# A change to a kernel

A Trainium2 kernel in raw Bass. Each change is traced through the code before it is run; then its result is given, and at the end why.

## The inputs

From the reference program:

~~~python
D_MODEL = 1024
BATCH = 1
SEQ = 256
DEPTH = 2
GRID_W = 64
CTX_LEN = 256
HEAD_DIM = 64
MIX_WIDTH = 1024
N_MOD = 9
FFN_HIDDEN = 2816
NORM_EPS = 1e-6
FOURIER_GROUPS = 4
FOURIER_WIDTH = FOURIER_GROUPS * HEAD_DIM
GLA_HEADS = 6
GLA_DK = 64
GLA_DV = 128
GLA_GATE_RANK = 16
GLA_TAU = 16.0
GLA_CHUNK = 64
CONV_GROUPS = 4
CONV_WIDTH = CONV_GROUPS * HEAD_DIM
CONV_TAPS = 3
DIFF_HEADS = 6
DIFF_DV = 2 * HEAD_DIM
Q_BLOCK = 128
ROPE_THETA = 10000.0
ROPE_AXIS_DIM = HEAD_DIM // 2
N_EVEN = (DEPTH + 1) // 2
N_ODD = DEPTH // 2
EVEN_SPLITS = (FOURIER_WIDTH, GLA_HEADS * GLA_DK, GLA_HEADS * GLA_DK, GLA_HEADS * GLA_DV, GLA_HEADS * GLA_DV, GLA_GATE_RANK, GLA_GATE_RANK)
EVEN_IN = sum(EVEN_SPLITS)
ODD_SPLITS = (CONV_WIDTH, CONV_WIDTH, CONV_WIDTH, DIFF_HEADS * 2 * HEAD_DIM, DIFF_HEADS * 2 * HEAD_DIM, DIFF_HEADS * DIFF_DV)
ODD_IN = sum(ODD_SPLITS)
N_MIXERS = 2
RET_QK_DIM = 256
RET_HEADS = D_MODEL // RET_QK_DIM
RET_V_DIM = 2 * RET_QK_DIM
RET_CHUNK = 128
def setup_inputs(seed=0):
    out = dict(first_inputs(seed))
    for name, value in second_inputs(seed + 1).items():
        if name != "x":
            out[name + "_2"] = value
    return out
def setup_inputs(seed=0):
    import zlib
    import numpy as np
    out = dict(_drawn_inputs(seed))
    spreads = {}
    factors = {'ada_b': 2.928,
     'norm_ffn1': 4.454,
     'norm_ffn2': 4.954,
     'gla_gate_b': 6.765,
     'gla_norm': 5.666,
     'conv_b': 187.438,
     'lambda_q1': 8.0,
     'lambda_k1': 8.0,
     'lambda_q2': 3.47,
     'diff_norm': 25.463,
     'rel_bias_2': 5.267}
    for name, (base, spread) in spreads.items():
        noise = np.random.default_rng([zlib.crc32(name.encode()), seed]).standard_normal(out[name].shape)
        drawn = base * np.exp(spread * noise) if base else spread * noise
        out[name] = jnp.asarray(drawn.astype(out[name].dtype))
    for name, factor in factors.items():
        out[name] = (out[name] * factor).astype(out[name].dtype)
    return out
~~~

## The kernel

This version passes the check below. Parts that the changes do not touch are left out, as marked.

~~~python
import math
from contextlib import ExitStack
import numpy as np
import concourse.bass as bass
from concourse import mybir
P = 128
F32 = mybir.dt.float32
F32R = mybir.dt.float32r
ALU = mybir.AluOpType
ACT = mybir.ActivationFunctionType
AX = mybir.AxisListType.X
D = 1024
KC = D // P
T = 256
# ... lines 15 to 26 left out
ATT_HEADS, ATT_GROUPS = 16, 3
# ... lines 28 to 42 left out
XN, MID, TEMPS, WORK = 0, 32768, 90496, 106880
# ... lines 44 to 51 left out
    def then_inc(self, signal, *events):
        signal.value += signal.step
        for event in events:
            assert self.ins is None or signal.at[event] == signal.value, (signal.name, event)
            assert self.ins is not None or event not in signal.at, (signal.name, event)
            signal.at[event] = signal.value
        if self.ins is not None:
            self.ins.then_inc(signal.sem, signal.step)
class Engine:
# ... lines 61 to 65 left out
    def wait_ge(self, signal, event):
        if self.eng is None:
            return
        n = signal.at[event]
        if n > self.waited.get(signal.name, 0):
            self.eng.wait_ge(signal.sem, n)
            self.waited[signal.name] = n
# ... lines 73 to 76 left out
    def activation(self, out, in_, func, scale=1.0, bias=0.0, accum=None):
        if accum is None:
            return Issued(self.eng and self.eng.activation(out, in_, func, bias=bias, scale=scale))
        return Issued(self.eng and self.eng.activation(out, in_, func, bias=bias, scale=scale, accum_out=accum))
    def tensor_tensor(self, out, a, b, op):
        return Issued(self.eng and self.eng.tensor_tensor(out, a, b, op))
# ... lines 83 to 100 left out
    def bank(self, name, signal, event, hold=False, of=None):
        if of is not None:
            b = of[self.turns.get(of, 0) % len(of)]
            self.turns[of] = self.turns.get(of, 0) + 1
        else:
            while self.turn in self.holds:
                self.turn = (self.turn + 1) % 8
            b = self.turn
            self.turn = (b + 1) % 8
        if hold:
            self.holds.add(b)
        if b in self.used:
            self.wait_ge(*self.used[b])
        self.used[b] = (signal, event)
        self.k.bank_at[name] = b
        return self.k.psum[b]
# ... lines 117 to 120 left out
        self.tag, self.hi, self.lo = tag, hi, lo
# ... lines 122 to 130 left out
    def place(self, name, at, shape, dtype=F32):
        key = (name, at)
        if key not in self.placed:
            self.placed[key] = self.nc.alloc_sbuf_tensor_at(name, shape, dtype, offset=self.work + at)
        return self.placed[key]
    def out_of(self, name):
        return self.psum[self.bank_at[name]]
# ... lines 138 to 179 left out
def act_split(e, name, ahead=2):
    k = e.k
    end = min(k.units[name].turn + ahead + 1, len(k.split))
    while e.splits < end:
# ... lines 184 to 187 left out
        e.activation(u.hi_flat, u.raw_flat, ACT.Copy).then_inc(k.w_hi, u.index)
# ... lines 189 to 204 left out
def project(e, u, c, x, n, bank, ks=range(KC), k0=0, start=True, stop=True):
# ... lines 206 to 210 left out
def project_first(e, us, x, n, names, taken, aside={}, order=range(KC)):
    banks, k0, kn = [e.bank(names[i], *taken[i]) for i in range(4)], order[0], order[-1]
# ... lines 213 to 238 left out
def pe_pair(e, u, x, n, names, taken):
    for q in range(2):
        bank = e.bank(names[q], *taken[q])
# ... lines 242 to 265 left out
    bank = e.bank(("ada", part), k.scalar, ("ada", part), hold=True) if c == 0 else k.out_of(("ada", part))
# ... lines 267 to 285 left out
    bank = e.bank(("fold", part), k.vector, ("mod", part))
# ... lines 287 to 300 left out
def act_rows(e, part):
    k = e.k
    e.wait_ge(k.product, rows_free(part))
    e.activation(k.ada_rows[:, rows_buffer(part), :], k.out_of(("ada", part))[:, 0:256], ACT.Copy).then_inc(
# ... lines 305 to 350 left out
        bank = e.bank(("ada", part), k.scalar, ("ada", part), hold=True) if h == 0 else k.out_of(("ada", part))
# ... lines 352 to 437 left out
def pe_rows(e, ncol, outs):
    k = e.k
    for c in range(ncol):
        e.wait_ge(k.vector, ("diag", e.diags))
        e.matmul(outs[c], k.ones[:, :], k.diag[:, e.diags % 4, :], True, True).then_inc(k.product, ("row", e.diags))
# ... lines 443 to 448 left out
def dve_diags(e, name, ncol):
# ... lines 450 to 453 left out
    for c in range(ncol):
        if e.diags >= 4:
            e.wait_ge(k.product, ("row", e.diags - 4))
        e.tensor_scalar(k.diag[:, e.diags % 4, :], k.ident[:, :], k.rs2[:, c:c + 1], ALU.mult).then_inc(
            k.vector, ("diag", e.diags))
# ... lines 459 to 461 left out
    bank = e.bank("spare", None, None)
# ... lines 463 to 465 left out
def pe_rms_rows(e, nid, n, taken):
# ... lines 467 to 483 left out
    rows = e.bank(("rows", nid), *taken, hold=True)
# ... lines 485 to 557 left out
    bank = k.out_of(name)
# ... lines 559 to 568 left out
    bank = k.out_of(name)
# ... lines 570 to 594 left out
def pe_ffn(e, f, w_in, w_out, x, n, between, gate):
    k, e.ada_owed = e.k, True
    for half, (j0, jn) in enumerate(HALVES):
        for j in range(j0, j0 + jn, 2):
            names = [in_name(f, j, base, q) for base in range(2) for q in range(2)]
            taken = [(k.scalar, (f, "silu", j, q)) for q in range(2)] + [(k.vector, (f, "gated", j, q)) for q in range(2)]
            if j == 0 and f == "a0":
                pass
            elif j == 0:
                us = [take(e, (f, "in", j, base), w_in, 0, KC, base * FFN, 256) for base in range(2)]
                project_first(e, us, x, n, names, taken)
            else:
                for base in range(2):
                    u = take(e, (f, "in", j, base), w_in, 0, KC, base * FFN + j * P, 256)
                    pe_pair(e, u, x, n, names[2 * base:2 * base + 2], taken[2 * base:2 * base + 2])
# ... lines 610 to 623 left out
def act_ffn(e, f, n, between, gate, after):
# ... lines 625 to 630 left out
    def hid_hi(half, j0, j, q):
# ... lines 632 to 635 left out
        e.activation(hid.hi[:, j - j0 + q, 0:n], k.tmp[:, q, 0:n], ACT.Copy).then_inc(k.scalar, (hid.tag, "hi", j - j0 + q))
# ... lines 637 to 690 left out
def pe_tiles(e, s, w, cols, x, n, taken, between, aside={}, order=range(KC)):
    names = [(s, c, q) for c in cols for q in range(2)]
    us = [take(e, (s, c), w, 0, KC, c, 256) for c in cols[0:2]]
    project_first(e, us, x, n, names[0:4], [taken(i) for i in range(4)], aside, order)
    between(e)
    for a, c in enumerate(cols[2:], 2):
        u = take(e, (s, c), w, 0, KC, c, 256)
        pe_pair(e, u, x, n, names[2 * a:2 * a + 2], [taken(2 * a), taken(2 * a + 1)])
# ... lines 699 to 743 left out
    bank = e.bank(("mean", which), k.vector, ("centred", which, KC - 2))
# ... lines 745 to 765 left out
def act_layer_norm(e, which, split=True):
# ... lines 767 to 783 left out
def dve_layer_norm(e, which, split=True):
# ... lines 785 to 818 left out
class Even:
    def __init__(self, k):
# ... lines 821 to 830 left out
        self.seg = k.diag[:, :, :].rearrange("p a b -> p (a b)")
# ... lines 832 to 834 left out
        self.att = [two[:, 0, :, :], two[:, 1, :, :], self.kd[:, 1, :, :]]
# ... lines 836 to 852 left out
EVEN_OUT, EVEN_HEADS = (0, 1, 2, 3), (4, 5, 6, 7)
# ... lines 854 to 875 left out
    bank = e.bank("even_g", k.scalar, "zg")
# ... lines 877 to 905 left out
        bank = e.bank(("gates", m, d), k.vector, ("biased", m, d))
# ... lines 907 to 910 left out
    bank = e.bank(("four_d", c), k.scalar, ("four_y", c))
# ... lines 912 to 927 left out
        bank = e.bank(("keys", m, d), k.scalar, ("ksn", m, d))
# ... lines 929 to 954 left out
def pe_pair_outputs(e, t, m):
    k = e.k
    banks = [e.bank(("gla", 2 * m + hl), k.vector, ("normed", "gla", 2 * m + hl), of=EVEN_HEADS) for hl in range(2)]
    for d in range(2):
        e.wait_ge(k.pooled, ("kept", m, d))
        for tb in range(4):
            for hl, par in ((0, 0), (0, 1), (1, 0), (1, 1)):
                ps = slice(64 * par, 64 * par + 64)
                mm = e.matmul(banks[hl][t.half(hl, par), tb * P:(tb + 1) * P],
                              t.att[m][ps, d, (4 * hl + tb) * 64:(4 * hl + tb + 1) * 64],
# ... lines 965 to 978 left out
def pe_pair_turn(e, t, m):
    k = e.k
    for hd in (2 * m, 2 * m + 1):
        bank = e.bank(("gla_turn", hd), k.vector, ("gla_y", hd), of=EVEN_HEADS)
# ... lines 983 to 986 left out
def pe_even_out(e):
# ... lines 988 to 990 left out
    taken = lambda i: (k.vector, ("h", s, 1, i), False, EVEN_OUT if i < 4 else None)
    pe_tiles(e, s, k.io["mix_w_out"][0], MIX_COLS, t.out, 2 * T, taken, pe_ada_step,
               {2: lambda e: [pe_pair_turn(e, t, m) for m in range(2)], 4: lambda e: pe_pair_outputs(e, t, 2),
                6: lambda e: pe_pair_turn(e, t, 2)})
def act_even(e):
    k, n = e.k, 2 * T
    t = Even(k)
    def qk(i, name):
        e.wait_ge(k.product, name)
        dst = t.qd[:, i, 1, :] if i < 3 else t.kd[:, i - 3, 1, :]
        e.activation(dst, k.out_of(name)[:, :], ACT.Copy, scale=GLA_DK ** -0.5 if i < 3 else 1.0).then_inc(k.scalar, ("qk", i))
# ... lines 1002 to 1004 left out
    e.activation(t.zg[96:128, :], k.out_of("even_g")[96:128, :], ACT.Copy).then_inc(k.scalar, "zg")
# ... lines 1006 to 1060 left out
def act_keys(e, t, m):
    k = e.k
    for d in range(2):
        e.wait_ge(k.product, ("keys", m, d))
        e.activation(t.ks[:, m, d, :], k.out_of(("keys", m, d))[:, :], ACT.Copy).then_inc(k.scalar, ("ksn", m, d))
def act_fourier(e, t, c):
    k = e.k
    for s in range(2):
# ... lines 1069 to 1072 left out
        e.activation(t.fa[:, s, :], k.out_of(("four_t", i))[:, :], ACT.Copy).then_inc(k.scalar, ("four_a", i))
    e.wait_ge(k.product, ("four_d", 2 * c + 1))
    e.activation(t.out.hi[:, c, :], k.out_of(("four_d", c))[:, :], ACT.Copy).then_inc(k.scalar, (("mix", 0), "hi", c))
    e.activation(t.fy[:, c, :], k.out_of(("four_d", c))[:, :], ACT.Copy).then_inc(k.scalar, ("four_y", c))
# ... lines 1077 to 1088 left out
def act_high(e, t, m):
    k = e.k
    for hd in (2 * m, 2 * m + 1):
        e.wait_ge(k.vector, ("gla_y", hd))
        e.activation(t.out.hi[:, 2 + hd, :], t.r[:, hd, :], ACT.Copy).then_inc(k.scalar, (("mix", 0), "hi", 2 + hd))
# ... lines 1094 to 1173 left out
def dve_inside(e, t, m):
# ... lines 1175 to 1178 left out
    for d in range(2):
        a = t.att[m][:, d, :].rearrange("p (a b) -> p a b", b=GLA_CHUNK)
# ... lines 1181 to 1232 left out
def pool_even(e):
# ... lines 1234 to 1244 left out
    for m in range(3):
        for d in range(2):
            a = t.att[m][:, d, :].rearrange("p (a b) -> p a b", b=GLA_CHUNK)
# ... lines 1248 to 1252 left out
    bank = e.bank(("rope", tag, i), k.vector, ("rope_sin", tag, i))
# ... lines 1254 to 1294 left out
ODD_OUT, ODD_CHUNKS = (4, 5, 6, 7), (2, 3, 4, 5, 6, 7, 0, 1)
# ... lines 1296 to 1304 left out
def pe_odd(e, x):
# ... lines 1306 to 1323 left out
        bank = e.bank((s, col, j), k.scalar, ("raw", "odd", i))
# ... lines 1325 to 1329 left out
    for b in range(12):
# ... lines 1331 to 1334 left out
        bank = e.bank(("odd_v", c, tb), k.vector, ("odd_v", c, tb), of=ODD_V)
# ... lines 1336 to 1359 left out
def pe_odd_out(e):
    k, s = e.k, ("mix", 1)
    e.ada_owed = True
    taken = lambda i: (k.vector, ("h", s, 1, i), False, ODD_OUT if i < 4 else None)
    pe_tiles(e, s, k.io["mix_w_out"][1], MIX_COLS, Odd(k).out, T, taken, pe_ada_step, order=ODD_CHUNKS)
def pe_diff_scores(e, t, i):
    k = e.k
    hd, qb = ODD_JOBS[i]
    banks = [e.bank(("diff", i, s), k.scalar, ("diff_exp", i, s), of=ODD_SCORES) for s in range(2)]
# ... lines 1369 to 1373 left out
def pe_diff_turn(e, t, i):
    k = e.k
    bank = e.bank(("diff_turn", i), k.scalar, ("aT", i), of=ODD_TURN)
# ... lines 1377 to 1380 left out
def pe_diff_values(e, t, i):
# ... lines 1382 to 1384 left out
    bank = e.bank(("diff_o", g), k.vector, ("diff_normed", 4 * g + 3), of=ODD_SUM) if at == 0 else k.out_of(("diff_o", g))
# ... lines 1386 to 1390 left out
def pe_diff_features(e, t, g):
    k = e.k
    bank = e.bank(("diff_f", g), k.vector, (("mix", 1), "lo", 3 + 2 * g), of=ODD_SCORES)
# ... lines 1394 to 1397 left out
def act_odd(e):
    k = e.k
    t = Odd(k)
    def z(i, name):
        e.wait_ge(k.product, name)
        e.activation(t.z3[:, i // 2, i % 2, :], k.out_of(name)[:, 0:T], ACT.Copy).then_inc(k.scalar, ("z", i))
    act_split(e, odd_unit(0)[0])
    for i in range(12):
# ... lines 1406 to 1411 left out
        bank = k.out_of((*name, j))
# ... lines 1413 to 1415 left out
        if i >= 6:
            e.activation(t.k[:, i - 6, T:2 * T], bank[:, T:2 * T], ACT.Copy).then_inc(k.scalar, ("k_ctx", i - 6))
        e.activation(t.raw[:, i % 4, :], bank[:, 0:T], ACT.Copy).then_inc(k.scalar, ("raw", "odd", i))
# ... lines 1419 to 1427 left out
    def turned(i):
# ... lines 1429 to 1431 left out
        e.activation(t.aT[:, i % t.NS, :, :], k.out_of(("diff_turn", i))[:, :].rearrange("p (a b) -> p a b", a=4),
                     ACT.Copy).then_inc(k.scalar, ("aT", i))
# ... lines 1434 to 1444 left out
    def high(g):
        e.wait_ge(k.product, ("diff_f", g))
        e.wait_ge(k.vector, "diff_gain")
        e.activation(t.out.hi[:, 2 + 2 * g:4 + 2 * g, :], k.out_of(("diff_f", g))[:, :].rearrange("p (a b) -> p a b", a=2),
                     ACT.Copy, scale=k.lam[:, 6:7]).then_inc(k.scalar, *[(("mix", 1), "hi", 2 + 2 * g + h) for h in range(2)])
# ... lines 1450 to 1476 left out
    for c in range(2):
        e.wait_ge(k.vector, ("conv", c, 4))
        e.activation(t.out.hi[:, c, :], t.y[:, c, :], ACT.Copy).then_inc(k.scalar, (("mix", 1), "hi", c))
# ... lines 1480 to 1612 left out
        self.S = k.place("rt_S", XN + 16384, [P, RET_HEADS, 384])
# ... lines 1614 to 1669 left out
    bank = e.bank(("ret_s", hd), k.vector, ("ret_S", hd))
# ... lines 1671 to 1681 left out
    bank = e.bank(("ret_o", hd, 0), k.scalar, ("ret_y", hd, 0))
    e.matmul(bank[:, :], t.S[:, hd, 0:P], t.v[:, 0, vs], True, True).then_inc(k.product, ("ret_o", hd, 0))
    bank = e.bank(("ret_o", hd, 1), k.scalar, ("ret_y", hd, 1))
# ... lines 1685 to 1689 left out
        bank = e.bank(("ret_t", hd, i), k.vector, ("ret_gated", hd, i))
# ... lines 1691 to 1696 left out
def act_retention(e):
    k = e.k
    t = Retention(k)
    def raw(i):
# ... lines 1701 to 1704 left out
        e.activation(t.raw[:, i % 4, :], k.out_of(name)[:, 0:T], ACT.Copy).then_inc(k.scalar, ("raw", "ret", i))
    def outputs(hd):
        for tb in range(TB):
# ... lines 1708 to 1710 left out
            e.activation(t.y[:, hd % 2, tb, :], k.out_of(("ret_o", hd, tb))[:, :], ACT.Copy, accum=t.sums(hd, tb)).then_inc(
# ... lines 1712 to 1722 left out
    def high(hd):
        for i in range(2):
            m = 4 * hd + 2 * i
            e.wait_ge(k.vector, ("ret_gated", hd, i))
            e.activation(t.out.hi[:, m:m + 2, :], t.gate[:, m:m + 2, :], ACT.Copy).then_inc(
# ... lines 1728 to 1742 left out
                k.scalar, ("ret_g", 2 * c + j))
        if c in (2, 4):
            outputs(c // 2 + 1)
            spreads(c // 2 + 1)
        if c in (1, 3, 5, 7):
            high(c // 2)
def dve_retention(e):
    k = e.k
    t = Retention(k)
    def turn(i):
        dve_rope(e, t, "ret", i, t.dst[i], t.cs[:, 0, i % 2, :], t.cs[:, 1, i % 2, :])
    def scores(hd):
        e.wait_ge(k.product, ("ret_s", hd))
        e.wait_ge(k.load("decay"), "decay")
        e.tensor_tensor(t.S[:, hd, :], k.out_of(("ret_s", hd))[:, 0:384], t.dec[:, hd, :], ALU.mult).then_inc(
            k.vector, ("ret_S", hd))
    def outputs(hd):
        e.wait_ge(k.scalar, ("ret_y", hd, 1))
        e.tensor_scalar(t.neg_mean(hd), t.sums(hd), -1.0 / RET_DV, ALU.mult).then_inc(k.vector, ("ret_mean", hd))
        e.wait_ge(k.scalar, ("ret_std", hd))
        e.reciprocal(t.rstd(hd), t.rstd(hd)).then_inc(k.vector, ("ret_rstd", hd))
        e.wait_ge(k.vector, ("ret_rstd", hd))
        for tb in range(TB):
            y = t.y[:, hd % 2, tb, :]
            e.tensor_scalar(y, y, t.neg_mean(hd, tb), ALU.add, t.rstd(hd, tb), ALU.mult).then_inc(
                k.vector, ("ret_normed", hd, tb))
    def gated(hd):
        for i in range(2):
            m = 4 * hd + 2 * i
            g = t.gate[:, m:m + 2, :]
            e.wait_ge(k.product, ("ret_t", hd, i))
            e.wait_ge(k.scalar, ("ret_g", m + 1))
            e.tensor_tensor(g, g, k.out_of(("ret_t", hd, i))[:, :].rearrange("p (a b) -> p a b", a=2), ALU.mult).then_inc(
                k.vector, ("ret_gated", hd, i))
        for i in range(2):
            m = 4 * hd + 2 * i
            e.wait_ge(k.scalar, ("ret", "hi", m + 1))
            e.tensor_tensor(t.out.lo[:, m:m + 2, :], t.gate[:, m:m + 2, :], t.out.hi[:, m:m + 2, :].bitcast(F32),
                            ALU.subtract).then_inc(k.vector, ("ret", "lo", m), ("ret", "lo", m + 1))
    work = {"scores": scores, "outputs": outputs, "turn": gated}
    dve_split(e, ("ret", 0))
    turn(0)
    turn(1)
    for c in range(2, 8):
        dve_split(e, ("ret", 256 * c))
        turn(2 * c - 2)
        turn(2 * c - 1)
    for c in range(8):
        dve_split(e, ("ret_v", c))
        for tb in range(TB):
            e.wait_ge(k.product, ("ret_v", c, tb))
            e.tensor_copy(t.v[:, tb, 256 * c:256 * c + 256], k.out_of(("ret_v", c, tb))[:, 0:256]).then_inc(
                k.vector, ("ret_v", c, tb))
        if c == 0:
            turn(14)
            turn(15)
        if c == 7:
            outputs(0)
        elif c in RET_V_WORK and c < 5:
            scores(RET_V_WORK[c][1])
    for c in range(8):
        dve_split(e, ("ret_g", c))
        if c == 1:
            outputs(1)
        if c in RET_G_WORK:
            kind, hd = RET_G_WORK[c]
            work[kind](hd)
def pool_retention(e):
    k = e.k
    t = Retention(k)
    for i in range(16):
        pool_rope(e, t, "ret", i, t.dst[i], t.cs[:, 0, i % 2, :])
class Dilated:
    NQ = ATT_GROUPS * 8
    PAIRS = ATT_HEADS // 2
    def __init__(self, k):
        self.q = k.place("at_q", MID, [P, self.NQ, T])
        self.k = k.place("at_k", MID + 24576, [P, self.NQ, T])
        self.oh = k.place("at_onehot", MID + 35328, [32, 3, 384])
        self.mk = k.place("at_mask", MID + 39936, [16, 3, 384])
# ... lines 1823 to 1828 stand in the diff
        self.e0 = [k.place("at_e0a", XN + 28672, [P, 2, 3, P]), k.place("at_e0b", MID + 71040, [P, 2, 3, P])]
        self.bias = [[k.hT[:, 3 * h:3 * h + 3, T:2 * T] for h in range(2)], [bias1[:, h, :, :] for h in range(2)]]
        for p in range(2, self.PAIRS):
            self.bias.append([w[:, p - 2:self.NQ:8, :] for w in (self.q, self.k)])
        self.out = Operand("att", k.place("at_hi", MID, [P, 8, T], F32R), k.place("at_lo", MID + 8192, [P, 8, T], F32R))
    def neg_max(self, p, r, h):
        at = (2 if r == 0 else 0) + h
        return self.sc[:, p, at:at + 1]
    def den(self, p, r, h=None):
        at = 6 if r == 0 else 4
        return self.sc[:, p, at:at + 2] if h is None else self.sc[:, p, at + h:at + h + 1]
    def inv(self, p, r, h=None):
        at = 10 if r == 0 else 8
        return self.sc[:, p, at:at + 2] if h is None else self.sc[:, p, at + h:at + h + 1]
    def rows(self, p, r, h):
        return self.e1[:, p % 2, h, :, :] if r else self.e0[p % 2][:, h, :, :]
ATT_SCORES, ATT_TURN, ATT_SUM = (0, 1, 2, 3), (4, 5), (6, 7)
ATT_V = [(j, g) for j in range(4) for g in range(3)]
def att_cols(part):
    return [3072 * part + 256 * c for c in range(12)]
def att_v_units(s):
    at = 3 * (s // 2) + 2 * (s % 2)
    return ATT_V[at:at + 2 - s % 2] if s < Dilated.PAIRS else []
def sp_bias_tables(e):
    k = e.k
    t = Dilated(k)
    e.wait_ge(k.product, (out_name("c0", 1, KC - 1), 1))
    e.dma_start(t.oh[:, :, :], k.io["onehot"]).then_inc(k.load("onehot"), "onehot")
    e.dma_start(t.mk[:, :, :], k.io["dist_mask"]).then_inc(k.load("mask"), "mask")
def sp_bias_rows(e):
    k = e.k
    t = Dilated(k)
    for g in range(3):
        e.wait_ge(k.vector, ("bias_rows", g))
        e.dma_start(k.io["bias_rows"][g], t.wide[:, g, :]).then_inc(k.load("bias_rows"), ("bias_rows", g))
def sp_bias_windows(p):
    def issue(e):
        k = e.k
        t = Dilated(k)
        e.wait_ge(k.load("bias_rows"), ("bias_rows", 2))
        e.wait_ge(k.pooled, ("normed", 1, KC - 1))
        for h in range(2):
            if p >= 2:
                e.wait_ge(k.vector, ("att_sum", p - 2, 1, 2))
            e.dma_start(t.bias[p][h], k.io["bias_windows"](2 * p + h)).then_inc(k.bias_in[2 * (p % 2) + h], p)
    return issue
def pe_dilated(e, x):
    k, w = e.k, e.k.io["attn_w_in"]
    t = Dilated(k)
    k.after(2, sp_bias_tables)
    for part in range(2):
        pe_tiles(e, ("att", part), w, att_cols(part), x, T, lambda i: (k.scalar, ("att", part, i)), lambda e: None)
        if part == 0:
            rel = k.small("rel_bias")
            for g in range(3):
                bank = e.bank(("bias_rows", g), k.vector, ("bias_rows", g))
                e.wait_ge(k.load("onehot"), "onehot")
                e.matmul(bank[0:16, 0:384], rel[0:32, 16 * g:16 * g + 16], t.oh[:, g, :], True, True).then_inc(
                    k.product, ("bias_rows", g))
            k.after(4, sp_bias_rows)
            k.after(7, sp_bias_windows(0))
            k.after(8, sp_bias_windows(1))
    for p, ahead in ((2, 7), (3, 9), (4, 10), (5, 12), (6, 13), (7, 15)):
        k.after(ahead, sp_bias_windows(p))
    def values_unit(u):
        j, g = u
        unit = take(e, ("att_v", j, g), w, 0, KC, 6144 + 1024 * g + 256 * j, 256)
        bank = e.bank(("att_v", j, g), k.vector, ("att_v", j, g), of=ATT_SUM)
        for tb in range(TB):
            last = project_rows(e, unit, x, tb, bank[:, 256 * tb:256 * tb + 256])
        last.then_inc(k.product, ("att_v", j, g))
        unit.last = ("att_v", j, g)
    for s in range(t.PAIRS):
        units = att_v_units(s)
        pe_att_scores1(e, t, s)
        if s >= 2:
            pe_att_values(e, t, s - 2)
        values_unit(units[0])
        if s:
            pe_att_turn1(e, t, s - 1, 0)
            pe_att_turn1(e, t, s - 1, 1)
        pe_att_scores0(e, t, s)
        if s:
            pe_att_turn1(e, t, s - 1, 2)
        if len(units) > 1:
            values_unit(units[1])
        if s:
            pe_att_turn0(e, t, s - 1)
def pe_att_out(e):
    k = e.k
    t = Dilated(k)
    def last_but_one(e):
        pe_att_values(e, t, t.PAIRS - 2)
        for r in range(3):
            pe_att_turn1(e, t, t.PAIRS - 1, r)
        pe_att_turn0(e, t, t.PAIRS - 1)
    taken = lambda i: (k.vector, ("h", "att_out", 1, i), False, ATT_SCORES if i < 4 else None)
    pe_tiles(e, "att_out", k.io["attn_w_out"], MIX_COLS, t.out, T, taken, lambda e: None,
             {5: last_but_one, 6: lambda e: pe_att_values(e, t, t.PAIRS - 1)})
def pe_att_scores1(e, t, p):
    k = e.k
    banks = [[e.bank(("att_s", p, h, i), k.vector, ("att_sum", p, h, i), of=ATT_SCORES) for h in range(2)] for i in range(2)]
    e.wait_ge(k.scalar, ("att", 1, 23))
    for g in range(3):
        for h in range(2):
            hs = slice(64 * h, 64 * h + 64)
            mm = e.matmul(banks[g // 2][h][:, g % 2 * T:(g % 2 + 1) * T], t.q[hs, 8 * g + p, P:T], t.k[hs, 8 * g + p, 0:T],
                          True, True)
            if g:
                mm.then_inc(k.product, ("att_s", p, h, g - 1))
def pe_att_scores0(e, t, p):
    k = e.k
    banks = [e.bank(("att_s", p, h, 2), k.vector, ("att_sum", p, h, 2), of=ATT_SCORES) for h in range(2)]
    for g in range(3):
        for h in range(2):
            hs = slice(64 * h, 64 * h + 64)
            mm = e.matmul(banks[h][:, g * P:(g + 1) * P], t.q[hs, 8 * g + p, 0:P], t.k[hs, 8 * g + p, 0:P], True, True)
            if g == 2:
                mm.then_inc(k.product, ("att_s", p, h, 2))
def pe_att_turn1(e, t, p, r):
    k = e.k
    bank = e.bank(("att_t", p, r), k.scalar, ("pT", p, r), of=ATT_TURN)
    for i in range(2):
        h, g = divmod(2 * r + i, 3)
        e.wait_ge(k.pooled, ("att_p", p, 1, h))
        for kb in range(2):
            mm = e.transpose(bank[:, (2 * i + kb) * P:(2 * i + kb + 1) * P], t.rows(p, 1, h)[:, g, kb * P:(kb + 1) * P])
    mm.then_inc(k.product, ("att_t", p, r))
def pe_att_turn0(e, t, p):
    k = e.k
    for h in range(2):
        bank = e.bank(("att_t", p, 3 + h), k.scalar, ("pT", p, 3 + h), of=ATT_TURN)
        e.wait_ge(k.pooled, ("att_p", p, 0, h))
        for g in range(3):
            mm = e.transpose(bank[:, g * P:(g + 1) * P], t.rows(p, 0, h)[:, g, :])
# ... lines 1964 to 1970 stand in the diff
        for kb in range(2):
            for h in range(2):
                at = 128 * (p % 2) + 64 * h
                out = bank[64 * h:64 * h + 64, kb * P:T]
                mm = e.matmul(out, t.v[:, j % 2, kb, g, at:at + 64],
                              t.pT[:, 3 * h + g, 2 * kb:2 + kb, :].rearrange("p a b -> p (a b)"), g == 0 and kb == 0,
                              g == 2 and kb == 1, loose=True)
    mm.then_inc(k.product, ("att_o", p))
def act_dilated(e):
    k = e.k
    t = Dilated(k)
    def out(part):
        def copy(i, name):
            e.wait_ge(k.product, name)
            if part and i >= 10:
                e.wait_ge(k.load("bias_rows"), ("bias_rows", 2))
            e.activation((t.k if part else t.q)[:, i, :], k.out_of(name)[:, 0:T], ACT.Copy).then_inc(
                k.scalar, ("att", part, i))
        return copy
    def exp(p, r):
        for h in range(2):
            E = t.rows(p, r, h)
            e.wait_ge(k.vector, ("att_max", p, r, h))
            e.activation(E, E, ACT.Exp, bias=t.neg_max(p, r, h), accum=t.den(p, r, h)).then_inc(k.scalar, ("att_exp", p, r, h))
    def turned(p, r):
        bank = k.out_of(("att_t", p, r))
        e.wait_ge(k.product, ("att_t", p, r))
        if p:
            e.wait_ge(k.product, ("att_o", p - 1))
        if r < 3:
            e.activation(t.pT[:, 2 * r:2 * r + 2, 1:3, :], bank[:, :].rearrange("p (a b c) -> p a b c", a=2, b=2),
                         ACT.Copy).then_inc(k.scalar, ("pT", p, r))
        else:
            at = 3 * (r - 3)
            e.activation(t.pT[:, at:at + 3, 0, :], bank[:, 0:3 * P].rearrange("p (a b) -> p a b", a=3), ACT.Copy).then_inc(
                k.scalar, ("pT", p, r))
    for part in range(2):
        over_tiles(e, ("att", part), att_cols(part), act_split, out(part), lambda e: None)
    for s in range(t.PAIRS + 2):
        units = att_v_units(s)
        if units:
            act_split(e, ("att_v", *units[0]))
        if s < t.PAIRS:
            exp(s, 1)
        if s == t.PAIRS:
# ... lines 2016 to 2028 stand in the diff
            act_split(e, ("att_v", *units[1]))
        if 1 <= s <= t.PAIRS:
            turned(s - 1, 3)
            turned(s - 1, 4)
def dve_dilated(e):
    k = e.k
    t = Dilated(k)
    over_tiles(e, ("att", 0), att_cols(0), dve_split, lambda i, name: None, lambda e: None)
    e.wait_ge(k.load("mask"), "mask")
    for g in range(3):
        e.wait_ge(k.product, ("bias_rows", g))
        e.tensor_tensor(t.wide[:, g, :], k.out_of(("bias_rows", g))[0:16, 0:384], t.mk[:, g, :], ALU.add).then_inc(
            k.vector, ("bias_rows", g))
    over_tiles(e, ("att", 1), att_cols(1), dve_split, lambda i, name: None, lambda e: None)
    def values(u):
        j, g = u
        e.wait_ge(k.product, ("att_v", j, g))
        e.wait_ge(k.pooled, ("normed", 1, KC - 1))
        if j >= 2:
            e.wait_ge(k.product, ("att_o", 2 * j - 3))
        e.tensor_copy(t.v[:, j % 2, :, g, :], k.out_of(("att_v", j, g))[:, :].rearrange("p (b c) -> p b c", b=TB)).then_inc(
            k.vector, ("att_v", j, g))
    def inverse(p, r):
        e.wait_ge(k.scalar, ("att_exp", p, r, 1))
        e.reciprocal(t.inv(p, r), t.den(p, r)).then_inc(k.vector, ("att_inv", p, r))
    for s in range(t.PAIRS + 2):
        units = att_v_units(s)
        if units:
            dve_split(e, ("att_v", *units[0]))
        if s == t.PAIRS:
            dve_split(e, ("att_out", 0))
        if 1 <= s <= t.PAIRS:
            inverse(s - 1, 0)
        if s < t.PAIRS:
            dve_att_sums1(e, t, s)
        if units:
            values(units[0])
        if s < t.PAIRS:
            dve_att_sums0(e, t, s)
# ... lines 2068 to 2074 stand in the diff
            values(units[1])
def dve_att_sums1(e, t, p):
    k = e.k
    for i in range(2):
        for h in range(2):
            E, turned = t.rows(p, 1, h), t.bias[p][h][:, :, ::-1]
            gs = slice(0, 2) if i == 0 else slice(2, 3)
            n = 2 - i
            e.wait_ge(k.product, ("att_s", p, h, i))
            e.wait_ge(k.bias_in[2 * (p % 2) + h], p)
            if p >= 2:
                e.wait_ge(k.product, ("att_t", p - 2, 2))
            e.scalar_tensor_tensor(E[:, gs, :], k.out_of(("att_s", p, h, i))[:, 0:n * T].rearrange("p (g c) -> p g c", g=n),
                                   HD ** -0.5, turned[:, gs, :], ALU.mult, ALU.add).then_inc(k.vector, ("att_sum", p, h, i))
    for h in range(2):
        e.wait_ge(k.vector, ("att_sum", p, h, 1))
        e.minus_max(t.neg_max(p, 1, h), t.rows(p, 1, h).rearrange("p g c -> p (g c)")).then_inc(k.vector, ("att_max", p, 1, h))
def dve_att_sums0(e, t, p):
    k = e.k
    for h in range(2):
        e.wait_ge(k.product, ("att_s", p, h, 2))
        if p >= 2:
            e.wait_ge(k.product, ("att_t", p - 2, 3 + h))
        e.scalar_tensor_tensor(t.rows(p, 0, h), k.out_of(("att_s", p, h, 2))[:, 0:3 * P].rearrange("p (g c) -> p g c", g=3),
                               HD ** -0.5, t.bias[p][h][:, :, ::-1][:, :, P:T], ALU.mult, ALU.add).then_inc(
                                   k.vector, ("att_sum", p, h, 2))
    for h in range(2):
        e.wait_ge(k.vector, ("att_sum", p, h, 2))
        e.minus_max(t.neg_max(p, 0, h), t.rows(p, 0, h).rearrange("p g c -> p (g c)")).then_inc(k.vector, ("att_max", p, 0, h))
def pool_dilated(e):
    k = e.k
    t = Dilated(k)
    for p in range(t.PAIRS):
        for r in (1, 0):
            for h in range(2):
                E = t.rows(p, r, h)
                e.wait_ge(k.vector, ("att_inv", p, r))
                e.tensor_scalar(E, E, t.inv(p, r, h), ALU.mult).then_inc(k.pooled, ("att_p", p, r, h))
START = [("a0", "in", 0, base) for base in range(2)]
def start_unit(e, i, book=False):
    part, c = divmod(i, 4)
    return take(e, ("ada", i), e.k.io["ada_w"][0], 0, KC, i * 256, 256, split=False, book=book)
def pe_start(e, x):
    k, n = e.k, 2 * T
    w = k.io["ffn1_w_in"][0]
    for base in range(2):
        take(e, START[base], w, 0, KC, base * FFN, 256, book=True)
    for c in range(4):
        start_unit(e, 4 + c, book=True)
        start_unit(e, c, book=True)
    stat = e.bank(("stat", 0), k.scalar, ("std", 0))
    e.wait_ge(k.vector, ("first_sum", KC - 1))
    for tb in range(n // P):
        mm = e.matmul(stat[:, tb:tb + 1], k.acc[:, tb * P:(tb + 1) * P], k.ones[:, 0:1], True, True)
    mm.then_inc(k.product, ("stat", 0))
    rows = e.bank(("rows", 0), k.vector, ("scaled", 0, KC - 1), hold=True)
    pe_rows(e, n // P, [rows[:, tb * P:(tb + 1) * P] for tb in range(n // P)])
    def modulation(c):
        bank = e.bank(("start", c), k.scalar, ("start", c))
        e.wait_ge(k.scalar, "cs")
        for at, i in enumerate((4 + c, c)):
            u = start_unit(e, i)
            for kk in range(KC):
                g = kk % 4
                mm = e.matmul(bank[32 * g:32 * g + 32, 0:256], k.cs[:, kk, 6 - 2 * at:38 - 2 * at], u.raw[:, kk, :],
                              at == 0 and kk < 4, at == 1 and kk >= 4, loose=True)
                if kk >= 4:
                    mm.then_inc(k.product, ("ada", i, kk))
            u.last = ("ada", i, KC - 1)
    def fold(c):
        bank = e.bank(("start_fold", c), k.vector, ("first_mod", c))
        e.wait_ge(k.scalar, ("start", c))
        e.wait_ge(k.load("fold"), "fold")
        for j in range(2):
            mm = e.matmul(bank[:, 4 * j:4 * j + 4], k.ada_rows[:, c % 2, j * P:(j + 1) * P], k.fold[:, 0:4], True, True)
        mm.then_inc(k.product, ("start_fold", c))
    names = [in_name("a0", 0, base, q) for base in range(2) for q in range(2)]
    taken = [(k.scalar, ("a0", "silu", 0, q)) for q in range(2)] + [(k.vector, ("a0", "gated", 0, q)) for q in range(2)]
    def products(kk, tiles):
        wait_operand(e, x, kk)
# ... lines 2155 to 2164 left out
    banks = [e.bank(names[i], *taken[i], hold=True) for i in range(4)]
# ... lines 2166 to 2176 left out
def act_start(e):
# ... lines 2178 to 2187 left out
    for c in range(4):
# ... lines 2189 to 2191 left out
        e.activation(k.ada_rows[:, c % 2, :], k.out_of(("start", c))[:, 0:256], ACT.Copy).then_inc(k.scalar, ("start", c))
# ... lines 2193 to 2275 left out
def act_program(e):
# ... lines 2277 to 2298 left out
    for kk in range(KC):
        e.wait_ge(k.vector, ("final_norm", kk))
        e.activation(k.x2.hi[:, kk, :], k.hT[:, kk, 0:T], ACT.Copy).then_inc(k.scalar, (("x", 6), "hi", kk))
# ... lines 2302 to 2373 left out
    for which, stage in ((0, "c0"), (1, "att_out"), (2, "c1")):
# ... lines 2375 to 2395 left out
def build(nc, io):
    with ExitStack() as ctx:
# ... lines 2398 to 2409 left out
        k.diag, k.lam = sb("diag", [P, 4, P]), sb("lam", [P, 8])
# ... lines 2411 to 2436 left out
        k.after = after
# ... lines 2438 to 2527 left out
PAIRS = {"ffn_w_up": "ffn_w_up_2", "ffn_w_down": "ffn_w_down_2"}
def kernel(**inp):
# ... lines 2530 to 2549 left out
    for n, src in PAIRS.items():
# ... lines 2551 to 2563 left out
~~~

## The check

Each version is built for the chip and then run in the instruction-level simulator with its race detector on. The run must end, and the outputs must be finite and agree with the reference within bounds. A version can fail by a data race, a semaphore race, a deadlock, NaN or inf, wrong values, a read of memory that it has not written, or a refusal by the build. The simulator fills memory that was never written with NaN and refuses most reads of bytes that still belong to an earlier tile.

## Change 1, to the kernel above

~~~diff
--- before.py
+++ after.py
@@ -1823,6 +1823,7 @@
         self.wide = k.place("at_wide", MID + 44544, [16, 3, 384])
         self.v = k.place("at_v", MID + 49152, [P, 2, TB, 3, 256])
         bias1 = k.place("at_bias1", MID + 55296, [P, 2, 3, T])
+        self.taken = k.place("at_taken", MID + 55296, [P, 2, T])
         self.pT = k.place("at_pT", MID + 61440, [P, 6, 3, P])
         self.sc = k.place("at_sc", MID + 70656, [P, self.PAIRS, 12])
         self.e1 = k.place("at_e1", XN + 16384, [P, 2, 2, 3, T])
@@ -1964,7 +1965,7 @@
         mm.then_inc(k.product, ("att_t", p, 3 + h))
 def pe_att_values(e, t, p):
     k, j = e.k, p // 2
-    bank = e.bank(("att_o", p), k.vector, ("att", "lo", p), of=ATT_SUM)
+    bank = e.bank(("att_o", p), k.scalar, ("att_taken", p), of=ATT_SUM)
     e.wait_ge(k.scalar, ("pT", p, 4))
     e.wait_ge(k.vector, ("att_v", j, 2))
     for g in range(3):
@@ -2016,13 +2017,17 @@
             act_split(e, ("att_out", 0))
         if s >= 2:
             e.wait_ge(k.product, ("att_o", s - 2))
-            if s < t.PAIRS:
-                e.wait_ge(k.vector, ("att_sum", s, 0, 2))
-            e.activation(t.out.hi[:, s - 2, :], k.out_of(("att_o", s - 2))[:, 0:T], ACT.Copy).then_inc(
-                k.scalar, ("att", "hi", s - 2))
+            e.wait_ge(k.vector, ("att", "lo", s - 4) if s >= 4 else ("att_sum", 1, 1, 2))
+            e.activation(t.taken[:, s % 2, :], k.out_of(("att_o", s - 2))[:, 0:T], ACT.Copy).then_inc(
+                k.scalar, ("att_taken", s - 2))
         if 1 <= s <= t.PAIRS:
             for r in range(3):
                 turned(s - 1, r)
+        if s >= 2:
+            e.wait_ge(k.scalar, ("att_taken", s - 2))
+            if s < t.PAIRS:
+                e.wait_ge(k.vector, ("att_sum", s, 0, 2))
+            e.activation(t.out.hi[:, s - 2, :], t.taken[:, s % 2, :], ACT.Copy).then_inc(k.scalar, ("att", "hi", s - 2))
         if s < t.PAIRS:
             exp(s, 0)
         if len(units) > 1:
@@ -2068,7 +2073,7 @@
             inverse(s, 1)
         if s >= 2:
             e.wait_ge(k.scalar, ("att", "hi", s - 2))
-            e.tensor_tensor(t.out.lo[:, s - 2, :], k.out_of(("att_o", s - 2))[:, 0:T], t.out.hi[:, s - 2, :].bitcast(F32),
+            e.tensor_tensor(t.out.lo[:, s - 2, :], t.taken[:, s % 2, :], t.out.hi[:, s - 2, :].bitcast(F32),
                             ALU.subtract).then_inc(k.vector, ("att", "lo", s - 2))
         if len(units) > 1:
             dve_split(e, ("att_v", *units[1]))
~~~

### Trace

1. The diff, hunk by hunk.
- Dilated: adds `at_taken` at `MID + 55296`, `[P, 2, T]`, in the bytes where `bias1` begins.
- `pe_att_values`: the release event of the `att_o` banks (`ATT_SUM` = 6, 7) becomes `(k.scalar, ("att_taken", p))`.
- `act_dilated`: a new copy from PSUM to `t.taken[:, s % 2, :]` signals `att_taken`. The `hi` copy moves below `turned(s - 1, 0..2)` and reads `taken`.
- `dve_dilated`: the `lo` subtract reads `taken` instead of PSUM.

2. Whose bytes does `at_taken` hold? It has 2·256 fp32 = 2048 bytes per partition, so MID+55296 to MID+57344, with slot 0 at 55296..56320 and slot 1 at 56320..57344.
- `bias1` is `[P, 2, 3, T]` at the same base, 6144 bytes, so `taken` covers g = 0 and g = 1 of `bias[1][0]`.
- `self.v` is `k.place("at_v", MID + 49152, [P, 2, TB, 3, 256])`. TB is 2, since `values` splits a 512-column bank with `b=TB` into 256-column rows. That is 2·2·3·256·4 = 12288 bytes, so 49152..61440, ending exactly where `at_pT` starts.
- The half `v[:, 1]` is therefore 55296..61440. `taken[:, 0]` is exactly `v[:, 1, 0, 0, :]`, and `taken[:, 1]` is `v[:, 1, 0, 1, :]`.

3. Is `bias1` finished with when `taken` is first written? Its readers are `dve_att_sums1` and `dve_att_sums0` for p = 1, and the last signals `("att_sum", 1, 1, 2)`. The write at s = 2 waits for that event, and at s = 3 the same event was already met. That alias is closed.

4. Is a `taken` slot reused safely against its own readers? At s = 4 the write waits for `("att", "lo", 0)`. The `lo` read itself waited for `("att", "hi", 0)`, so both readers of slot 0 are done. At s = 9 it waits for `("att", "lo", 5)`, same parity, same result. Reuse among `taken` accesses holds.

5. When is `v[:, 1]` live? `att_v_units` gives s=0: (0,0),(0,1); s=1: (0,2); s=2: (1,0),(1,1); s=3: (1,2); s=4: (2,0),(2,1); s=5: (2,2); s=6: (3,0),(3,1); s=7: (3,2). `values` writes `t.v[:, j % 2, :, g, :]`, so (1,0) at s = 2 writes `v[:, 1, :, 0, :]`, including the bytes of `taken[:, 0]`.

6. Does anything order that DVE copy against the ACT write at s = 2?
- ACT at s = 2: `exp(2, 1)` waits for `att_max(2,1,h)`, then ACT waits for `("att_o", 0)` and `att_sum(1,1,2)`, and writes `taken[:, 0]`. On DVE, `values((1,0))` comes after `dve_att_sums1(2)`, so no event ACT has waited for follows it.
- DVE: `values((1,0))` waits for `("att_v", 1, 0)`, `normed`, and has j < 2, so no `att_o` wait.
- PE at s = 2: `pe_att_values(0)` and then `values_unit((1,0))`. Could that unit's bank wait carry the order? The turns of `ATT_SUM` are (0,0)→6, (0,1)→7, (0,2)→6, att_o 0→7, (1,0)→6, (1,1)→7. Bank 6 was last used by `("att_v", 0, 2)` on the vector engine. Only (1,1) waits for `att_taken 0`, on bank 7.
- The weight split of unit (1,0) is issued by `act_split` before the new write in ACT's order, so it does not carry completion of that write either.

Hence ACT's write of `taken[:, 0]` and DVE's write of `v[:, 1, 0, 0, :]` both become possible after PE's `att_o 0` and are unordered. The Trainium skill's architecture overview says that engines run in parallel and are ordered only through semaphores. This is a write-write data race on 1024 bytes in each partition.

7. Do later trips add to it? At s = 4, ACT writes `taken[:, 0]` after `att_o 2` and `lo 0`. PE's p = 3 products at s = 5 still read `v[:, 1, 0, 0, 128:256]`. PE's `att_o 3` is not awaited before that write, so values of group 0 are overwritten or raced. At s = 3 the write to slot 1 likewise meets live data of (1,1). Even a fortunate order at s = 2 loses one of the two contents: if V lands last, `hi` and `lo` read V rows; if `taken` lands last, V is corrupted for p = 2 and 3.

8. Does the moved `hi` copy introduce its own fault? `hi[:, s-2]` overwrites `q[:, s-2]`, part of `bias[s][0]`; the retained wait for `("att_sum", s, 0, 2)` covers its last read. The added wait for `att_taken` covers the same-engine read-after-write of `taken`. Its neighbours are `turned`, which needs transposes of pair s−1, and `exp(s, 0)`.

9. Can the new waits form a cycle? `turned(s-1, 2)` needs PE's third transpose, which follows `pe_att_scores0(s)`. Those scores need banks freed by `att_sum(s, ..)` on DVE, and DVE waits there for nothing from this trip's `hi`. The first two transposes need `ATT_TURN` banks, released by earlier `turned` calls. Bank 7 for (1,1) waits for `att_taken 0`, which needs only `att_o 0` and earlier events. No cycle shows.

10. Are operands legal? ACT reads PSUM and writes fp32 SBUF. DVE's subtract has two SBUF inputs starting at partition 0, the same quadrant. Both are allowed.

11. Weighing. The build has no visible reason to refuse, and no deadlock shows. The overlay on `v[:, 1]` gives an unordered pair at s = 2, present on every schedule because no event links the two writes. Wrong values would follow too, but the race is met first. The forecast is a data race on the bytes shared by `at_taken` and `at_v`.

Verdict before the run: it fails with a data race (chance of passing: 3 in 100).

### Result

The version failed with a data race.

~~~text
RaceCondition: Single-core race (core 0)
WRITE(at_v_117) without proper synchronization with prior op WRITE(at_taken_119) which is Activation instruction #1014, but this WRITE is only synchronized with Activation instructions through #1011.
Prior Instruction I-21580 : ACT Activation wait:S[s_product]>=1016 out=[dt.float32@at_taken_119_set:[[512, 128], [1, 256]]] in=[dt.float32@bank6_set:[[512, 128], [1, 256]], 0, 1, 0] func=ActivationFunctionType.Copy  update:S[s_scalar]++1
Current Instruction I-25467 : DVE TensorCopy wait:S[s_product]>=1017 out=[dt.float32@at_v_117_set+1536:[[3072, 128], [768, 2], [1, 256]]] in=[dt.float32@bank7_set:[[512, 128], [1, 512]]]  update:S[s_vector]++1
~~~

## Trying a fix

Step 6 found this pair: the prior write is ACT's copy of `att_o 0` from bank 6 to `at_taken`; the current one is DVE's bank-7 copy to `at_v`, whose +1536 elements (half 1, g = 0) start at MID+55296. `taken` needs bytes free through s = 9.

~~~diff
--- before.py
+++ after.py
@@ -1824,5 +1824,5 @@
         self.v = k.place("at_v", MID + 49152, [P, 2, TB, 3, 256])
         bias1 = k.place("at_bias1", MID + 55296, [P, 2, 3, T])
-        self.taken = k.place("at_taken", MID + 55296, [P, 2, T])
+        self.taken = k.hT[:, 0:2, T:2 * T]
         self.pT = k.place("at_pT", MID + 61440, [P, 6, 3, P])
         self.sc = k.place("at_sc", MID + 70656, [P, self.PAIRS, 12])
~~~

`hT[:, 0:2, T:2 * T]` has the same shape and, among the printed lines, only `bias[0][0]` uses it. Its last reader precedes `att_sum(1, 1, 2)`, which ACT already awaits, and `lo` events guard slot reuse. The residual stays in columns 0:T. No space is added. The risk is a left-out user of the context columns after pair 0; steps 4, 8 and 9 otherwise hold. Chance of passing: 88 in 100.

The patched version passed the check.

The run confirms that `hT[:, 0:2, T:2 * T]` can hold `taken`; it was not run on a chip. The patch cures the overlap, keeps every wait of the change and gives up nothing of it. "The residual stays in columns 0:T" guesses at left-out lines. "ACT's copy of `att_o 0`" is likely rather than shown, since the message names no event.

## Why change 1 failed

The deciding rule is in the message: a write must be ordered after an earlier write by another engine to the same bytes. The skill's overview also says that engines synchronize only through semaphores. Before the change nothing lay in SBUF between `att_o` and `hi`, and DVE's own wait for `("att_sum", 1, 1, 2)`, ahead of its `minus_max`, put the last `bias1` read before the V write.

A chip would be harmed (not run): in either order one content is lost.

The trace in hindsight. The verdict was right. Steps 2 and 6 decided it: the offset 55296, then the missing order between the ACT and DVE writes. Step 6 is false in its banks: "att_o 0→7, (1,0)→6, (1,1)→7". The message shows the `att_o` result in bank6 and the V unit in bank7, so (1,1) takes bank 6 by the same alternation. Step 9 repeats it with "Bank 7 for (1,1)". The count assumed that `turns` starts at zero; earlier users of an equal tuple may have moved it, in lines left out. The conclusion stands, because the bank of (1,0) still carries no wait for `att_taken`. Step 7's overwriting of live V is a second effect of the same overlay; the patched version lacks it. Step 9's absence of deadlock is borne out by the patched version, whose run ended with the same waits.

To carry over. When a new buffer is placed by offset over a region, work out the byte range of every buffer that spans those bytes, not only the one that starts there, and check every two accesses to shared bytes of which at least one is a write. Where they run on different engines, a wait or a chain of waits must order them. No write may land while the old content is still to be read.
